# A change to a kernel

A Trainium2 kernel in raw Bass. Each change is traced through the code before it is run; then its result is given, and at the end why.

## The inputs

From the reference program:

~~~python
D_MODEL = 2048
BATCH = 1
SEQ = 256
DEPTH = 2
CHUNK = 64
EPS = 1e-6
RET_HEADS = 8
RET_DK = 128
RET_DV = 128
RET_QK_WIDTH = RET_HEADS * RET_DK
RET_WIDTH = RET_HEADS * RET_DV
LRU_WIDTH = D_MODEL // 2
LRU_BLOCKS = 8
LRU_BW = LRU_WIDTH // LRU_BLOCKS
CONV_WIDTH = 4
LRU_C = 8.0
HYB_IN = 2 * RET_QK_WIDTH + 2 * RET_WIDTH + 2 * LRU_WIDTH
HYB_OUT = RET_WIDTH + LRU_WIDTH
ROPE_BASE = 10000.0
ATT_HEADS = 32
ATT_KV = 4
ATT_GROUP = ATT_HEADS // ATT_KV
ATT_HD = 64
ATT_QKV = (ATT_HEADS + 2 * ATT_KV) * ATT_HD
WINDOW = 128
WIN_CHUNKS = WINDOW // CHUNK
FF = 4 * D_MODEL
N_EVEN = (DEPTH + 1) // 2
N_ODD = DEPTH // 2
kernel_name = 'hybrid_retention_rglru_swa_sink_trunk'
_drawn_inputs = setup_inputs
def setup_inputs(seed: int = 0) -> dict:
    key = jax.random.key(seed)
    ks = jax.random.split(key, 20)
    f32 = jnp.float32
    nrm = lambda k, shape, scale: jax.random.normal(k, shape, f32) * scale
    u = jax.random.uniform(ks[10], (N_EVEN, LRU_WIDTH), f32, 0.9, 0.999)
    a0 = u ** (1.0 / LRU_C)
    lam = jnp.log(a0) - jnp.log1p(-a0)
    return {
        'x': nrm(ks[0], (BATCH, SEQ, D_MODEL), 1.0),
        'norm_mix_w': 1.0 + nrm(ks[1], (DEPTH, D_MODEL), 0.02),
        'norm_mlp_w': 1.0 + nrm(ks[2], (DEPTH, D_MODEL), 0.02),
        'final_norm_w': 1.0 + nrm(ks[3], (D_MODEL,), 0.02),
        'hyb_w_in': nrm(ks[4], (N_EVEN, D_MODEL, HYB_IN), D_MODEL ** -0.5),
        'ret_norm_w': 1.0 + nrm(ks[5], (N_EVEN, RET_WIDTH), 0.02),
        'lru_conv_w': nrm(ks[6], (N_EVEN, CONV_WIDTH, LRU_WIDTH), CONV_WIDTH ** -0.5),
        'lru_conv_b': nrm(ks[7], (N_EVEN, LRU_WIDTH), 0.01),
        'lru_w_a': nrm(ks[8], (N_EVEN, LRU_BLOCKS, LRU_BW, LRU_BW), LRU_BW ** -0.5),
        'lru_b_a': nrm(ks[9], (N_EVEN, LRU_WIDTH), 0.01),
        'lru_w_x': nrm(ks[11], (N_EVEN, LRU_BLOCKS, LRU_BW, LRU_BW), LRU_BW ** -0.5),
        'lru_b_x': nrm(ks[12], (N_EVEN, LRU_WIDTH), 0.01),
        'lru_lambda': lam,
        'hyb_w_out': nrm(ks[13], (N_EVEN, HYB_OUT, D_MODEL), HYB_OUT ** -0.5),
        'attn_w_qkv': nrm(ks[14], (N_ODD, D_MODEL, ATT_QKV), D_MODEL ** -0.5),
        'attn_sinks': nrm(ks[15], (N_ODD, ATT_HEADS), 0.5),
        'attn_w_out': nrm(ks[16], (N_ODD, ATT_HEADS * ATT_HD, D_MODEL), (ATT_HEADS * ATT_HD) ** -0.5),
        'mlp_w_up': nrm(ks[17], (DEPTH, D_MODEL, FF), D_MODEL ** -0.5),
        'mlp_w_down': nrm(ks[18], (DEPTH, FF, D_MODEL), FF ** -0.5),
    }
def setup_inputs(seed=0):
    import zlib
    import numpy as np
    out = dict(_drawn_inputs(seed))
    spreads = {}
    factors = {'norm_mix_w': 2.779,
     'final_norm_w': 8.704,
     'ret_norm_w': 6.304,
     'lru_conv_b': 3.024,
     'lru_b_a': 64.0,
     'lru_b_x': 64.0,
     'attn_sinks': 64.0,
     'norm_mlp_w': 8.0}
    for name, (base, spread) in spreads.items():
        noise = np.random.default_rng([zlib.crc32(name.encode()), seed]).standard_normal(out[name].shape)
        drawn = base * np.exp(spread * noise) if base else spread * noise
        out[name] = __import__('jax').numpy.asarray(drawn.astype(out[name].dtype))
    for name, factor in factors.items():
        out[name] = (out[name] * factor).astype(out[name].dtype)
    return out
~~~

## The kernel

This version passes the check below. Parts that the changes do not touch are left out, as marked.

~~~python
from contextlib import ExitStack
import numpy as np
import concourse.bass as bass
from concourse import mybir
from concourse.alu_op_type import AluOpType as ALU
ACT = mybir.ActivationFunctionType
F32 = mybir.dt.float32
F32R = mybir.dt.float32r
AX_X = mybir.AxisListType.X
P = 128
QUAD = 32
QUADRANTS = P // QUAD
D_MODEL = 2048
SEQ = 256
TT = SEQ // P
KT = D_MODEL // P
NB = 512
COLS = D_MODEL // NB
# ... lines 19 to 21 left out
EPS = 1e-6
RET_HEADS = 8
RET_DK = 128
# ... lines 25 to 33 left out
PAIRS = GROUP // 2
# ... lines 35 to 37 left out
UNITS = 4
HALVES = 8
RING = 4
AHEAD = 4
MIX_IN = [("xb", 0), ("gate", 0), ("q", 0), ("k", 0), ("v", 0), ("g", 0),
          ("xb", 1), ("gate", 1), ("q", 1), ("k", 1), ("v", 1), ("g", 1)]
MIX_COL = {"q": 0, "k": 2, "v": 4, "g": 6, "xb": 8, "gate": 10}
# ... lines 45 to 51 left out
BLOCKS = (MIX_IN + RESIDUAL + mlp_blocks("res")
          + [("kv", 0)] + [("aq", g) for g in range(KV)] + RESIDUAL + mlp_blocks("fin"))
NBLK = len(BLOCKS)
# ... lines 55 to 76 left out
def piece(b, k):
    for first in (b, b - 1):
        if first in WOVEN:
            d, h = WOVEN_ORDER[HALVES * (b - first) + k]
# ... lines 81 to 86 left out
def lru_steps(b, k):
    return [(LRU_IN_SLOT[b - d], d * HALVES + k) for d in (1, 0) if b - d in LRU_IN_SLOT]
ATT_LATE = 1
def total(kinds, each):
    out = [0]
    for kind, _ in BLOCKS:
        out.append(out[-1] + (each if kind in kinds else 0))
# ... lines 94 to 100 stand in the diff
N_MOVED = total(TURNED - DIRECT, 2)
N_SPLIT = total(SPLIT, 2)
def out_at(kind, b):
# ... lines 104 to 109 stand in the diff
    def plus(self, start, per):
        return start if self.i is None else self.i * per + start
    def halves(self, n):
        return self.plus(self.b * HALVES + n, PERIOD * HALVES)
    def count(self, table, at, more=0):
        x = self.b + at
        per = table[x + PERIOD] - table[x] if self.i is not None else 0
        return self.plus(table[x] + more, per)
def run_slots(engine, body):
    def line(first, last):
        for b in range(first, last):
            body(Slot(b))
# ... lines 122 to 132 left out
def rope_table():
    half = RET_DK // 2
# ... lines 135 to 143 left out
def build(nc, t):
    ctx = ExitStack()
    with ctx:
        def sb(name, shape, dt=F32):
            return ctx.enter_context(nc.sbuf_tensor(name, shape, dt))
        def sem(name):
            return ctx.enter_context(nc.semaphore(name))
        raw = sb("raw", [P, UNITS, KT // UNITS, NB])
        w_hi = sb("w_hi", [P, RING, 2, NB], F32R)
        w_lo = sb("w_lo", [P, RING, 2, NB], F32R)
        a_hi = sb("a_hi", [P, KT, SEQ], F32R)
        a_lo = sb("a_lo", [P, KT, SEQ], F32R)
        b_hi = sb("b_hi", [P, KT, SEQ], F32R)
        b_lo = sb("b_lo", [P, KT, SEQ], F32R)
        x = sb("x", [P, TT, D_MODEL])
        stage = sb("stage", [P, TT, NB])
        turn = sb("turn", [P, TT, NB])
        junk = sb("junk", [P, NB])
        ident = sb("ident", [P, P])
        rope = sb("rope", [P, TT, RET_DK])
        vec_rows = sb("vec_rows", [P, 2, P])
        vecs = sb("vecs", [P, 136])
        sums = sb("sums", [P, 5, TT, COLS])
        ms = sb("ms", [P, 5, TT])
# ... lines 168 to 173 stand in the diff
        def take(*shape):
            n = int(np.prod(shape))
            at = place["at"]
            place["at"] = at + n
            assert place["at"] <= AREA, (place["at"], AREA)
# ... lines 179 to 186 left out
        xb_t = take(LG, TAPS - 1 + SEQ)
# ... lines 188 to 206 left out
        qq_t = take(PAIRS, SEQ)
# ... lines 208 to 214 left out
        den = take(TT, GROUP)
        den_s = take(TT, GROUP)
        den_i = take(TT, GROUP)
        final_w = take(D_MODEL)
        acc = ctx.enter_context(nc.psum_tensor("acc", [P, 2, TT, NB], F32))
# ... lines 220 to 225 stand in the diff
        zeros_done = sem("zeros_done")
        ident_loaded = sem("ident_loaded")
        norm0_loaded = sem("norm0_loaded")
        vecs_loaded = sem("vecs_loaded")
        rope_loaded = sem("rope_loaded")
# ... lines 231 to 234 left out
        raw_loaded = [sem(f"raw_loaded{q}") for q in range(UNITS)]
        hi_ready = sem("hi_ready")
        lo_ready = sem("lo_ready")
        half_used = sem("half_used")
        evac_act = sem("evac_act")
        evac_dve = sem("evac_dve")
# ... lines 241 to 243 left out
        turned = sem("turned")
        turned_hi = sem("turned_hi")
        turned_out = sem("turned_out")
        summed = sem("summed")
        ms_ready = sem("ms_ready")
        rms_ready = sem("rms_ready")
# ... lines 250 to 290 left out
        tile_done = sem("tile_done")
        y_act = sem("y_act")
        y_dve = sem("y_dve")
        stored = sem("stored")
# ... lines 295 to 297 left out
        def vec(c):
            return vecs[:, c:c + 1]
# ... lines 300 to 302 left out
        def stationary(b):
            from_b = (MIX_OUT0 <= b < MLP0 or ATT_OUT0 <= b < MLP1
                      or BLOCKS[b][0] == "down" or (b >= MLP0 and BLOCKS[b][0] in ("res", "fin")))
            return (b_hi, b_lo) if from_b else (a_hi, a_lo)
        def target(b):
            kind, j = BLOCKS[b]
            if kind == "up":
                return b_hi, b_lo, COLS * j, None
# ... lines 311 to 333 stand in the diff
            def load(slot, view):
                for q in range(UNITS):
# ... lines 336 to 343 stand in the diff
                    load_first(lambda g, d: w_in[MIX_COL[kind] + j, g])
                else:
                    load(Slot(b), lambda g, d: w_in[MIX_COL[kind] + j, g])
            w_out = units(t["hyb_w_out"][0])
            for j in range(COLS):
                load(Slot(MIX_OUT0 + j), lambda g, d: w_out[j + d, g])
            def load_mlp(layer, first):
                up = units(t["mlp_w_up"][layer])
                down = t["mlp_w_down"][layer].rearrange(
                    "(c g k p) (j n) -> c j g p k n", p=P, k=KT // UNITS, g=UNITS, n=NB)
                with sp.Fori(0, CHUNKS - 1) as c:
                    for j in range(COLS):
                        load(Slot(first + j, c), lambda g, d: up[c * COLS + j + d, g])
# ... lines 357 to 359 left out
                for j in range(COLS):
                    load(Slot(first + PERIOD * c + j), lambda g, d: up[c * COLS + j + d, g])
                for j in range(COLS):
                    load(Slot(first + PERIOD * c + COLS + j), lambda g, d: down[c, j + d, g])
            load_mlp(0, MLP0)
            w_qkv = units(t["attn_w_qkv"][0])
            qkv = [KV] + list(range(KV))
            for n in range(len(qkv)):
                load(Slot(QKV0 + n), lambda g, d: w_qkv[qkv[n + d], g])
            w_att = units(t["attn_w_out"][0])
            for j in range(COLS):
                load(Slot(ATT_OUT0 + j), lambda g, d: w_att[j + d, g])
# ... lines 372 to 384 stand in the diff
            pool.wait_ge(x_loaded[1], 16)
            rows = [("norm_mlp_w", 0, KT), ("norm_mix_w", 1, 2 * KT), ("norm_mlp_w", 1, 3 * KT)]
            for name, layer, r0 in rows:
                pool.dma_start(vec_rows[r0:r0 + KT, 0, :],
                               t[name][layer].rearrange("(k p) -> k p", p=P)).then_inc(vecs_loaded, 16)
# ... lines 390 to 396 left out
            def load_gate_w(half):
# ... lines 398 to 403 left out
            pool.wait_ge(x_loaded[COLS - 1], 16)
# ... lines 405 to 407 left out
            def link(ins):
                links[0] += 1
                ins.then_inc(pool_chain, 1)
                pool.wait_ge(pool_chain, links[0])
            for n in range(LRU_BLOCKS):
# ... lines 413 to 417 left out
                pool.wait_ge(turned_out, INIT_HALVES + N_TURNED[1 + 6 * (n // LG) + 1])
# ... lines 419 to 423 left out
                nc.gpsimd.tensor_tensor(gel2[:, :], gel[:, :], g, ALU.mult).then_inc(poly_done, 1)
                pool.wait_ge(gelsig_done, n + 1)
                nc.gpsimd.tensor_tensor(gel2[:, :], gel[:, :], g, ALU.mult).then_inc(gelu_done, 1)
            pool.wait_ge(turned_out, INIT_HALVES + N_TURNED[MIX_OUT0])
# ... lines 428 to 431 left out
        def _(act):
            def cut_hi(slot, n):
                d, h = divmod(n, HALVES)
                if slot.b * HALVES + n >= NBLK * HALVES:
                    return
                if slot.i is None and slot.b == 0 and d == 0:
                    act.wait_ge((raw_loaded if h % 2 else raw_first)[h // 2], 16)
                elif h % 2 == 0:
                    act.wait_ge(raw_loaded[h // 2], slot.plus(16 * (slot.b + d + 1), 16 * PERIOD))
                if slot.b * HALVES + n >= RING:
                    act.wait_ge(half_used, slot.halves(n - RING + 1))
                nc.scalar.activation(w_hi[:, h % RING], raw[:, h // 2, 2 * (h % 2):2 * (h % 2) + 2, :],
                                     ACT.Copy).then_inc(hi_ready, 1)
            def turned_parts(hi, kt, scale, n_turned, n_banks, by_quadrant=False):
                act.wait_ge(turned, n_turned)
                src = (turn if by_quadrant else bank)[:, n_banks, :].rearrange("p (k s) -> p k s", k=2)
                if scale is None:
                    nc.scalar.activation(hi[:, kt:kt + 2, :], src, ACT.Copy).then_inc(turned_hi, 1)
                else:
                    nc.scalar.activation(hi[:, kt, :], src[:, 0, :], ACT.Copy, scale=vec(scale))
                    nc.scalar.activation(hi[:, kt + 1, :], src[:, 1, :], ACT.Copy,
                                         scale=vec(scale + 1)).then_inc(turned_hi, 1)
            def square_sums(norm, j):
                for tt in range(TT):
                    if (norm, j, tt) == (0, 0, 0):
                        act.wait_ge(zeros_done, ZEROS_GROUPS)
                    else:
                        act.wait_ge(summed, TT * (COLS * norm + j) + tt)
                    nc.scalar.activation(junk[:, :], x[:, tt, j * NB:(j + 1) * NB], ACT.Square,
                                         accum_out=sums[:, norm, tt, j:j + 1]).then_inc(summed, 1)
# ... lines 462 to 464 left out
            def leave(slot, kind, j):
# ... lines 466 to 471 left out
                for tt in range(TT):
                    src = acc[:, b % 2, tt, :]
                    s = rinv[:, norm, tt:tt + 1]
                    if kind == "g":
                        nc.scalar.activation(sig_g[:, tt, :], src, ACT.Sigmoid, scale=s).then_inc(sig_g_done, 1)
                    if kind == "v":
                        ins = nc.scalar.activation(v_tok[:, tt, :], src, ACT.Copy, scale=s)
                    elif kind == "kv":
                        nc.scalar.activation(v_att[:, tt, :], src[:, KV * HD:], ACT.Copy, scale=s)
                        ins = nc.scalar.activation(
# ... lines 482 to 484 left out
                    else:
                        ins = nc.scalar.activation(stage[:, tt, :], src, ACT.Relu if kind == "up" else ACT.Copy, scale=s)
                    ins.then_inc(evac_act, 1)
                if kind == "up":
                    for tt in range(TT):
                        act.wait_ge(evac_act, slot.count(N_EVAC_ACT, -1, tt + 1))
                        nc.scalar.activation(stage[:, tt, :], stage[:, tt, :], ACT.Square).then_inc(squared, 1)
            def lru(n, step):
                if step == 5:
                    act.wait_ge(gates_done, n + 1)
                    act.wait_ge(soft_ready, 1)
                    for m, col in enumerate((V_BA, V_BX)):
                        nc.scalar.activation(ri[:, m, :], bank[:, 3, m * SEQ:(m + 1) * SEQ], ACT.Sigmoid,
                                             bias=vec(col + n)).then_inc(sig_done, 1)
                    act.wait_ge(poly_done, n + 1)
                    nc.scalar.activation(gel[:, :], gel2[:, :], ACT.Sigmoid, scale=GELU_2C).then_inc(gelsig_done, 1)
                if step == 6:
                    act.wait_ge(sig_done, 2 * n + 1)
                    nc.scalar.activation(a_lru[:, :], ri[:, 0, :], ACT.Exp,
                                         scale=soft[:, 6, n:n + 1]).then_inc(a_done, 1)
                    nc.scalar.activation(th[:, :], ri[:, 0, :], ACT.Tanh,
                                         scale=soft[:, 7, n:n + 1]).then_inc(th_done, 1)
                if step == 7:
                    act.wait_ge(th_safe, n + 1)
                    nc.scalar.activation(th[:, :], th[:, :], ACT.Sqrt).then_inc(root_done, 1)
                if step == 9:
                    act.wait_ge(lru_done, n + 1)
                    nc.scalar.activation(b_hi[:, 8 + n, :], h_lru[:, :], ACT.Copy).then_inc(lru_hi, 1)
            def retention(half, k):
                if k == 4:
                    act.wait_ge(ret_out, half + 1)
                    for tt in range(TT):
                        nc.scalar.activation(o_tok[:, tt, :], bank[:, tt, :], ACT.Copy).then_inc(ret_evac, 1)
                if k == 6:
                    act.wait_ge(ret_ms_ready, half + 1)
                    nc.scalar.activation(ret_ms[:, :], ret_ms[:, :], ACT.Sqrt).then_inc(ret_rms_ready, 1)
            def attention(g, k):
                for tt in range(TT) if k == 3 else ():
                    n = TT * g + tt
                    act.wait_ge(max_done, n + 1)
                    for h in range(GROUP):
                        s = bank[:, 2 - 2 * tt + h // PAIRS, P * (h % PAIRS):P * (h % PAIRS) + P]
                        nc.scalar.activation(probs[:, tt, h, :], s, ACT.Exp, scale=SCALE,
                                             bias=neg_m[:, tt, h:h + 1], accum_out=den[:, tt, h:h + 1])
                    nc.scalar.activation(den_s[:, tt, :], den_s[:, tt, :], ACT.Exp).then_inc(exp_done, 1)
                for tt in range(TT) if k == 6 + ATT_LATE else ():
                    act.wait_ge(att_done, TT * g + tt + 1)
                    nc.scalar.activation(b_hi[:, PAIRS * g:PAIRS * (g + 1), tt * P:(tt + 1) * P],
                                         bank[:, 2 - 2 * tt, :].rearrange("p (q s) -> p q s", q=PAIRS),
                                         ACT.Copy).then_inc(att_hi, 1)
            def post(slot, k):
# ... lines 536 to 541 left out
                if k == 1 + late(b) and kind in ("res", "fin"):
                    act.wait_ge(evac_dve, slot.count(N_EVAC_DVE, 0))
                    square_sums(next_norm(b), j)
                if kind in SPLIT and k == out_at(kind, b):
                    hi, _, kt, scale = target(b)
                    for m in range(2):
                        turned_parts(hi, kt + 2 * m, None if scale is None else scale + 2 * m,
# ... lines 549 to 556 stand in the diff
            act.wait_ge(table_loaded, 1)
            def x_part(j, m):
                turned_parts(a_hi, COLS * j + 2 * m, COLS * j + 2 * m, 2 * j + m + 1, 2 * (j % 2) + m)
# ... lines 560 to 568 stand in the diff
            def first_slot(k):
                if k in (0, 2):
                    x_parts(2 + k // 2)
                if 3 <= k < 3 + COLS:
                    square_sums(0, k - 3)
                if k == 7:
                    root(0)
            def body(slot):
                for k in range(HALVES):
# ... lines 578 to 581 left out
                    if slot.i is None and b == 1 and k == 6:
                        act.wait_ge(vecs_ready, 2)
                        act.wait_ge(soft_abs, 1)
                        nc.scalar.activation(soft[:, 1, :], soft[:, 0, :], ACT.Exp, scale=-1.0).then_inc(soft_exp, 1)
                    if slot.i is None and b - 1 >= 0 and b - 1 < NBLK:
# ... lines 587 to 589 left out
                        if kind == "v":
                            retention(j, k)
                        if kind == "aq":
                            attention(j, k)
                    cut_hi(slot, AHEAD + k)
# ... lines 595 to 606 stand in the diff
                    xs = x[:, tt, j * NB:(j + 1) * NB]
                    nc.scalar.activation(xs, xs, ACT.Copy, scale=rinv[:, 4, tt:tt + 1]).then_inc(y_act, 1)
        @block.vector
        def _(dve):
            links = [0]
            def link(ins):
                links[0] += 1
                ins.then_inc(chain, 1)
                dve.wait_ge(chain, links[0])
            def cut_lo(slot, n):
                h = n % HALVES
                if slot.b * HALVES + n >= NBLK * HALVES:
                    return
                dve.wait_ge(hi_ready, slot.halves(n + 1))
                nc.vector.tensor_tensor(w_lo[:, h % RING], raw[:, h // 2, 2 * (h % 2):2 * (h % 2) + 2, :],
                                        w_hi[:, h % RING].bitcast(F32), ALU.subtract).then_inc(lo_ready, 1)
            def turned_parts(hi, lo, kt, scale, n_split, n_banks, by_quadrant=False):
                dve.wait_ge(turned_hi, n_split)
                src = (turn if by_quadrant else bank)[:, n_banks, :].rearrange("p (k s) -> p k s", k=2)
                if scale is None:
                    nc.vector.tensor_tensor(lo[:, kt:kt + 2, :], src, hi[:, kt:kt + 2, :].bitcast(F32),
                                            ALU.subtract).then_inc(turned_out, 1)
                else:
                    for e in range(2):
                        ins = nc.vector.scalar_tensor_tensor(
                            lo[:, kt + e, :], src[:, e, :], vec(scale + e), hi[:, kt + e, :].bitcast(F32),
                            ALU.mult, ALU.subtract)
                    ins.then_inc(turned_out, 1)
            def mean_square(norm, n_sums):
                dve.wait_ge(summed, n_sums)
                link(nc.vector.tensor_reduce(ms[:, norm, :], sums[:, norm, :, :], AX_X, ALU.add))
                nc.vector.tensor_scalar(ms[:, norm, :], ms[:, norm, :], 1.0 / D_MODEL, EPS,
                                        ALU.mult, ALU.add).then_inc(ms_ready, 1)
            def weigh(j):
                dve.wait_ge(final_loaded, 16)
                for tt in range(TT):
                    dve.wait_ge(summed, N_SUMS[NBLK - COLS + j] + TT * COLS + tt + 1)
                    xs = x[:, tt, j * NB:(j + 1) * NB]
                    nc.vector.tensor_tensor(xs, xs, final_w[:, j * NB:(j + 1) * NB], ALU.mult).then_inc(weighted, 1)
            def inverse(norm):
                dve.wait_ge(rms_ready, norm + 1)
                nc.vector.reciprocal(rinv[:, norm, :], rms[:, norm, :]).then_inc(rinv_ready, 1)
            def rotate():
                s = stage[:, :, :].rearrange("p t (h two d) -> p t h two d", h=HG, two=2)
                o = turn[:, :, :].rearrange("p t (h two d) -> p t h two d", h=HG, two=2)
                half = RET_DK // 2
# ... lines 653 to 662 left out
                nc.vector.tensor_tensor(y2, y2, tmp[:, 1], ALU.add).then_inc(rotated, 1)
# ... lines 664 to 681 left out
            def lru(n, step):
                xb = xb_t[:, n % LG, :]
                if step == 2:
                    link(nc.vector.tensor_scalar(xc[:, :], xb[:, 0:SEQ], vec(V_CONV + n), vec(V_CB + n),
                                                 ALU.mult, ALU.add))
                    for tap in range(1, TAPS):
                        ins = nc.vector.scalar_tensor_tensor(
# ... lines 689 to 732 left out
            def attention(g, k):
# ... lines 734 to 763 left out
                for tt in range(TT) if k == 6 + ATT_LATE else ():
                    dve.wait_ge(att_hi, TT * g + tt + 1)
                    to = slice(PAIRS * g, PAIRS * (g + 1)), slice(tt * P, (tt + 1) * P)
# ... lines 767 to 769 left out
            def turn_quadrants(slot, k, kind, j):
# ... lines 771 to 777 left out
                if k == min(at) and kind == "res":
                    dve.wait_ge(evac_dve, slot.count(N_EVAC_DVE, 0))
# ... lines 780 to 788 left out
                done = sum(n for tick, n in at.items() if tick < k)
                for n in range(done, done + at[k]):
                    a, f = divmod(n, QUADRANTS)
                    ins = nc.vector.transpose(dst[f * QUAD:(f + 1) * QUAD, :, :, a, :],
                                              src[a * QUAD:(a + 1) * QUAD, :, :, f, :])
                if k == max(at):
                    ins.then_inc(turned_out if kind in DIRECT else turned, 2)
# ... lines 796 to 798 left out
            def post(slot, k):
# ... lines 800 to 803 left out
                if k == late(b) and kind in ("res", "down", "fin"):
                    dve.wait_ge(half_used, slot.halves(late(b)))
                    for tt in range(TT):
                        xs = x[:, tt, j * NB:(j + 1) * NB]
                        nc.vector.tensor_tensor(xs, xs, acc[:, b % 2, tt, :], ALU.add).then_inc(evac_dve, 1)
                if k == 1 + late(b):
# ... lines 810 to 813 left out
                    if kind == "g":
                        for tt in range(TT):
                            dve.wait_ge(evac_act, slot.count(N_EVAC_ACT, -1, tt + 1))
                            link(nc.vector.tensor_tensor(turn[:, tt, :], stage[:, tt, :], sig_g[:, tt, :], ALU.mult))
                            nc.vector.tensor_tensor(turn[:, tt, :], turn[:, tt, :], o_tok[:, tt, :],
                                                    ALU.mult).then_inc(gated, 1)
# ... lines 820 to 827 left out
                if kind in TURNED and k == out_at(kind, b):
                    for m in range(2):
                        if kind in SPLIT:
                            hi, lo, kt, scale = target(b)
                            turned_parts(hi, lo, kt + 2 * m, None if scale is None else scale + 2 * m,
                                         slot.count(N_SPLIT, -1, INIT_HALVES + m + 1), m, kind in BY_QUADRANT)
                        elif kind in PLAIN:
                            dve.wait_ge(turned, slot.count(N_MOVED, -1, INIT_HALVES + m + 1))
                            nc.vector.tensor_copy(plain_target(kind, j)(m),
                                                  bank[:, m, :].rearrange("p (k s) -> p k s", k=2)
                                                  ).then_inc(turned_out, 1)
                if k == 3 + late(b) and kind == "fin" and j < COLS - 1:
                    weigh(j)
                if k == 3 and kind == "res" and j == COLS - 1:
                    mean_square(next_norm(b), slot.count(N_SUMS, 0, TT * COLS))
                if k == 5 and kind == "res" and j == COLS - 1:
                    inverse(next_norm(b))
            nc.vector.memset(junk[:, :], 0.0).then_inc(junk_zeroed, 1)
            dve.wait_ge(vecs_turned, 1)
            nc.vector.tensor_copy(vecs[:, 0:KT], bank[:, 3, 0:KT]).then_inc(vecs_ready, 1)
            dve.wait_ge(vecs_ready, 1)
            def x_part(j, m):
                turned_parts(a_hi, a_lo, COLS * j + 2 * m, COLS * j + 2 * m, 2 * j + m + 1, 2 * (j % 2) + m)
# ... lines 851 to 859 stand in the diff
            def first_slot(k):
                if k in (0, 2):
                    x_parts(2 + k // 2)
                if k == 5:
                    dve.wait_ge(vecs_turned, 2)
                    nc.vector.tensor_copy(vecs[:, KT:136], bank[:, 2, KT:136]).then_inc(vecs_ready, 1)
                if k == 7:
                    mean_square(0, TT * COLS)
            def body(slot):
                for k in range(HALVES):
# ... lines 870 to 879 left out
                    if slot.i is None and b - 1 >= 0 and b - 1 < NBLK:
                        kind, j = BLOCKS[b - 1]
                        if kind == "v":
                            retention(j, k)
                        for n, step in lru_steps(b, k):
                            lru(n, step)
                        if kind == "aq":
                            attention(j, k)
# ... lines 888 to 902 stand in the diff
                dve.wait_ge(weighted, TT * (COLS - 1))
                ys = x[:, tt, NB:2 * NB]
                nc.vector.tensor_scalar(ys, ys, r, None, ALU.mult).then_inc(y_dve, 1)
                nc.vector.scalar_tensor_tensor(xs, xs, r, final_w[:, last], ALU.mult, ALU.mult).then_inc(y_dve, 1)
        @block.tensor
        def _(pe):
            def products(slot, k):
                b, h = piece(slot.b, k)
                hi, lo = stationary(b)
                pe.wait_ge(lo_ready, slot.halves(k + 1))
                for e in range(2):
                    kt = 4 * row_groups(b)[h // 2] + 2 * (h % 2) + e
                    wh, wl = w_hi[:, k % RING, e, :], w_lo[:, k % RING, e, :]
                    first, last = h == 0 and e == 0, h == HALVES - 1 and e == 1
                    for tt in range(TT):
                        xh, xl = (s[:, kt, tt * P:(tt + 1) * P] for s in (hi, lo))
                        a = acc[:, b % 2, tt, :]
                        nc.tensor.matmul(a, xh, wh, start=first, stop=False)
# ... lines 921 to 932 stand in the diff
                            wh, wl = w_hi[:, k % RING, e, :], w_lo[:, k % RING, e, :]
                            a = acc[:, b % 2, tt, :]
                            last = k == HALVES - 1 and e == 1
# ... lines 936 to 942 stand in the diff
                        for tt in range(TT):
                            c = (2 * m + e) * P
                            ins = nc.tensor.transpose(
                                bank[:, banks + m, e * SEQ + tt * P:e * SEQ + (tt + 1) * P],
                                src[:, tt, c:c + P], ident[:, :])
                    ins.then_inc(turned, 1)
            def post(slot):
# ... lines 950 to 965 left out
                pe.wait_ge(turned_out, slot.count(N_TURNED, -1, INIT_HALVES))
# ... lines 967 to 977 left out
            def ret_score(half, h):
                if h == 0:
                    pe.wait_ge(turned_out, INIT_HALVES + N_TURNED[4 + 6 * half])
                    pe.wait_ge(sig_done, 2 * (LG * (half + 1) - 1))
                if h >= 2:
                    pe.wait_ge(ret_decayed, HG * half + h - 1)
# ... lines 984 to 987 left out
            def ret_value(half, h):
                if h == 0:
                    pe.wait_ge(evac_act, N_EVAC_ACT[5 + 6 * half])
                pe.wait_ge(ret_decayed, HG * half + h + 1)
# ... lines 992 to 995 left out
                ins = nc.tensor.matmul(bank[:, 1, c], p[:, 2 * P:], v_tok[:, 1, c], start=False, stop=True)
                if h == HG - 1:
                    ins.then_inc(ret_out, 1)
# ... lines 999 to 1003 left out
            def att_scores(g, tt):
                if tt == 0:
# ... lines 1006 to 1008 left out
                    pe.wait_ge(turned_out, INIT_HALVES + N_TURNED[QKV0 + 2 + g])
                for q in range(PAIRS):
                    for e in range(2):
                        for n in (2 * tt, 2 * tt + 1):
# ... lines 1013 to 1015 left out
                            ins = nc.tensor.matmul(
# ... lines 1017 to 1020 left out
                ins.then_inc(scores_done, 1)
            def att_turn(g, tt):
                pe.wait_ge(probs_ready, TT * g + tt + 1)
                for h in range(GROUP):
                    ins = nc.tensor.transpose(
                        bank[:, 2 - 2 * tt + h // PAIRS, P * (h % PAIRS):P * (h % PAIRS) + P],
                        probs[:, tt, h, :], ident[:, :])
                ins.then_inc(probs_turned, 1)
            def att_value(g, tt):
                pe.wait_ge(values_ready, 1)
                pe.wait_ge(probs_t_ready, TT * g + tt + 1)
                o = bank[:, 2 - 2 * tt, :].rearrange("p (q s) -> p q s", q=PAIRS)
                for n in (2 * tt, 2 * tt + 1):
                    v = v_att[:, tt, :] if n % 2 else v_even[:, n // 2, :]
                    qs = slice((n % 2) * CHUNK, (n % 2 + 1) * CHUNK)
                    for e in range(2):
                        ins = nc.tensor.matmul(
                            o[e * HD:(e + 1) * HD, :, qs], v[:, g * HD:(g + 1) * HD],
                            probs_t[:, tt, PAIRS * e:PAIRS * (e + 1), qs], start=True, stop=True)
                ins.then_inc(att_done, 1)
            def attention(g, k):
                for what, tt in {1: [(att_scores, 0)], 2: [(att_scores, 1)],
                                 4 + ATT_LATE: [(att_turn, 0), (att_turn, 1)],
                                 5 + ATT_LATE: [(att_value, 0), (att_value, 1)]}.get(k, []):
# ... lines 1045 to 1063 stand in the diff
                    if BLOCKS[b - 2][0] in BY_ACT:
                        pe.wait_ge(evac_act, slot.count(N_EVAC_ACT, -1))
                    else:
                        pe.wait_ge(evac_dve, slot.count(N_EVAC_DVE, -1))
# ... lines 1068 to 1074 stand in the diff
                    if b == ATT_OUT0 and k == 0:
                        pe.wait_ge(att_lo, TT * (KV - 1))
                    if b - 1 == ATT_OUT0 and k == 0:
                        pe.wait_ge(att_lo, TT * KV)
                    if b in WOVEN and k == HALVES - 2:
                        if BLOCKS[b - 1][0] in BY_ACT:
                            pe.wait_ge(evac_act, slot.count(N_EVAC_ACT, 0))
                        else:
# ... lines 1083 to 1089 stand in the diff
                    if b == 0 and k == 5:
                        pe.wait_ge(vecs_loaded, 144)
                        pe.wait_ge(turned_out, INIT_HALVES)
                        nc.tensor.transpose(bank[:, 2, 0:4 * KT], vec_rows[0:4 * KT, 0, :], ident[0:4 * KT, 0:4 * KT])
                        nc.tensor.transpose(bank[:, 2, 4 * KT:136], vec_rows[0:72, 1, :],
                                            ident[0:72, 0:72]).then_inc(vecs_turned, 1)
                    if b == 0 and k in X_TURN_AT:
                        j = X_TURN_AT[k]
                        pe.wait_ge(x_loaded[j], 16)
                        if j == 1:
                            pe.wait_ge(vecs_ready, 1)
                        else:
                            pe.wait_ge(turned_out, 2 * (j - 1))
# ... lines 1103 to 1132 left out
~~~

## The check

Each version is built for the chip and then run in the instruction-level simulator with its race detector on. The run must end, and the outputs must be finite and agree with the reference within bounds. A version can fail by a data race, a semaphore race, a deadlock, NaN or inf, wrong values, a read of memory that it has not written, or a refusal by the build. The simulator fills memory that was never written with NaN and refuses most reads of bytes that still belong to an earlier tile. The race detector takes semaphore waits and drains, with what follows from them, as order. Queue order serves between TensorE's matmuls and transposes, except in the row-tile case below; on another engine it does not order a compute instruction's write after an earlier compute instruction's read, whatever the distance. It also counts as data races, when nothing orders them, two engines on one PSUM bank and 32-partition quadrant, reads included; two matmuls from different row tiles of one tiling mode into one bank and quadrant; and two Pool instructions in which different Q7 cores both read or both write the same 16 partitions, the cores being counted from each operand's start partition. A wait on an engine's compute instruction covers its earlier compute instructions. Most reads of SBUF or PSUM bytes last written under another tensor's name are refused, padding included.

## Change 1, to the kernel above

~~~diff
--- before.py
+++ after.py
@@ -94,7 +94,7 @@
     return out
 INIT_HALVES = 2 * COLS
 X_TURN_AT = {0: 1, 1: 2, 3: 3}
-ZEROS_GROUPS = 3
+ZEROS_GROUPS = 2
 N_EVAC_ACT = total(BY_ACT, TT)
 N_EVAC_DVE = total({"res", "down", "fin"}, TT)
 N_TURNED = total(TURNED, 2)
@@ -104,6 +104,7 @@
     return (max(QUADRANTS_AT[kind]) if kind in BY_QUADRANT else TURN_AT[kind]) + 1 + late(b)
 N_SQUARED = total({"up"}, TT)
 N_SUMS = total({"res", "fin"}, TT)
+SUMMED_FIRST = N_SUMS[NBLK - 1] + TT * COLS
 class Slot:
     def __init__(self, b, i=None):
         self.b, self.i = b, i
@@ -168,6 +169,7 @@
         rms = sb("rms", [P, 5, TT])
         rinv = sb("rinv", [P, 5, TT])
         soft = sb("soft", [P, 8, LRU_BLOCKS])
+        last_sum = sb("last_sum", [P, 1])
         AREA = 12300
         area = sb("area", [P, AREA])
         place = {"at": 0}
@@ -220,6 +222,12 @@
         bank = ctx.enter_context(nc.psum_tensor("bank", [P, 4, NB], F32))
         x_loaded = [sem(f"x_loaded{j}") for j in range(COLS)]
         x_first = sem("x_first")
+        raw_second = sem("raw_second")
+        x_turned = sem("x_turned")
+        x_hi = sem("x_hi")
+        x_lo = sem("x_lo")
+        hi_first = sem("hi_first")
+        lo_first = sem("lo_first")
         raw_first = [sem(f"raw_first{q}") for q in range(UNITS)]
         table_loaded = sem("table_loaded")
         junk_zeroed = sem("junk_zeroed")
@@ -311,23 +319,23 @@
             if kind == "g":
                 return b_hi, b_lo, HG * j, V_RET + HG * j
             return a_hi, a_lo, COLS * j, V_NORM[next_norm(b)] + COLS * j
+        def units(w):
+            return w.rearrange("(g k p) (c n) -> c g p k n", p=P, k=KT // UNITS, n=NB)
         block = ctx.enter_context(nc.Block())
         @block.sync
         def _(sp):
             x_dram = t["x"].rearrange("a (t p) d -> p (a t) d", p=P)
-            sp.dma_start(ident[:, :], t["ident"]).then_inc(ident_loaded, 16)
             def load_x(c0, c1, signal):
                 sp.dma_start(x[:, :, c0:c1], x_dram[:, :, c0:c1]).then_inc(signal, 16)
             def load_first(view):
+                load_x(0, NB // 2, x_first)
+                load_x(NB // 2, NB, x_loaded[0])
                 for q in range(UNITS):
                     w = view(q, 0)
-                    if q == 0:
-                        load_x(0, NB // 2, x_first)
-                    elif q > 1:
+                    if q > 1:
                         load_x(q * NB, (q + 1) * NB, x_loaded[q])
-                    sp.dma_start(raw[:, q, 0:2], w[:, 0:2]).then_inc(raw_first[q], 16)
-                    if q == 0:
-                        load_x(NB // 2, NB, x_loaded[0])
+                    if q > 0:
+                        sp.dma_start(raw[:, q, 0:2], w[:, 0:2]).then_inc(raw_first[q], 16)
                     sp.dma_start(raw[:, q, 2:4], w[:, 2:4]).then_inc(raw_loaded[q], 16)
                     if q == 0:
                         load_x(NB, 2 * NB, x_loaded[1])
@@ -336,8 +344,6 @@
                     b, k = piece(slot.b, 2 * q)
                     sp.wait_ge(lo_ready, slot.halves(2 * q + 2 - HALVES))
                     sp.dma_start(raw[:, q], view(row_groups(b)[k // 2], b - slot.b)).then_inc(raw_loaded[q], 16)
-            def units(w):
-                return w.rearrange("(g k p) (c n) -> c g p k n", p=P, k=KT // UNITS, n=NB)
             w_in = units(t["hyb_w_in"][0])
             for b, (kind, j) in enumerate(MIX_IN):
                 if b == 0:
@@ -372,13 +378,15 @@
             load_mlp(1, MLP1)
             y_dram = t["out"].rearrange("a (t p) d -> p (a t) d", p=P)
             half = D_MODEL // 2
-            for tt in range(TT):
-                for m in range(2):
-                    sp.wait_ge(y_act, 2 * tt + m + 1)
-                    sp.wait_ge(y_dve, 2 * tt + m + 1)
-                    sp.dma_start(y_dram[:, tt, m * half:(m + 1) * half],
-                                 x[:, tt, m * half:(m + 1) * half]).then_inc(stored, 16)
-            sp.wait_ge(stored, 16 * 2 * TT)
+            for m in range(2):
+                sp.wait_ge(y_act, m + 1)
+                sp.wait_ge(y_dve, m + 1)
+                sp.dma_start(y_dram[:, 0, m * half:(m + 1) * half],
+                             x[:, 0, m * half:(m + 1) * half]).then_inc(stored, 16)
+            for j, scaled, n in ((1, y_dve, 3), (0, y_act, 3), (3, y_dve, 4), (2, y_act, 4)):
+                sp.wait_ge(scaled, n)
+                sp.dma_start(y_dram[:, 1, j * NB:(j + 1) * NB], x[:, 1, j * NB:(j + 1) * NB]).then_inc(stored, 16)
+            sp.wait_ge(stored, 16 * 6)
         @block.gpsimd
         def _(pool):
             nc.gpsimd.memset(xb_t[:, :, 0:TAPS - 1], 0.0).then_inc(zeroed, 1)
@@ -549,8 +557,12 @@
                                      slot.count(N_MOVED, -1, INIT_HALVES + m + 1), m, kind in BY_QUADRANT)
                 if k == 4 and kind == "res" and j == COLS - 1:
                     root(next_norm(b))
+            w0 = units(t["hyb_w_in"][0])[MIX_COL[MIX_IN[0][0]], 0]
+            act.dma_start(ident[:, :], t["ident"]).then_inc(ident_loaded, 16)
             act.dma_start(vec_rows[0:KT, 0, :],
                           t["norm_mix_w"][0].rearrange("(k p) -> k p", p=P)).then_inc(norm0_loaded, 16)
+            act.dma_start(raw[:, 0, 0:1], w0[:, 0:1]).then_inc(raw_first[0], 16)
+            act.dma_start(raw[:, 0, 1:2], w0[:, 1:2]).then_inc(raw_second, 16)
             act.wait_ge(zeroed, 1)
             nc.scalar.activation(soft[:, 0, 0:TAPS - 1], xb_t[:, 0, 0:TAPS - 1], ACT.Square).then_inc(table_loaded, 1)
             act.wait_ge(vecs_ready, 1)
@@ -560,9 +572,17 @@
             def x_parts(j):
                 for m in range(2):
                     x_part(j, m)
-            for m in range(2):
-                x_part(0, m)
-                cut_hi(Slot(0), m)
+            def first_half():
+                for e in range(2):
+                    act.wait_ge((x_turned, turned)[e], 1)
+                    nc.scalar.activation(a_hi[:, e, :], bank[:, 2 * e, 0:SEQ], ACT.Copy,
+                                         scale=vec(e)).then_inc((x_hi, turned_hi)[e], 1)
+                    act.wait_ge((raw_first[0], raw_second)[e], 16)
+                    nc.scalar.activation(w_hi[:, 0, e, :], raw[:, 0, e, :],
+                                         ACT.Copy).then_inc((hi_first, hi_ready)[e], 1)
+            first_half()
+            x_part(0, 1)
+            cut_hi(Slot(0), 1)
             cut_hi(Slot(0), 2)
             x_parts(1)
             cut_hi(Slot(0), 3)
@@ -595,12 +615,20 @@
             run_slots(act, body)
             last = slice((COLS - 1) * NB, COLS * NB)
             for tt in range(TT):
-                act.wait_ge(evac_dve, N_EVAC_DVE[NBLK - 1] + tt + 1)
-                act.wait_ge(summed, N_SUMS[NBLK - 1] + TT * COLS + tt)
-                nc.scalar.activation(junk[:, :], x[:, tt, last], ACT.Square,
-                                     accum_out=sums[:, 4, tt, COLS - 1:COLS]).then_inc(summed, 1)
+                if tt < TT - 1:
+                    parts = [(tt + 1, slice(0, NB), last_sum)]
+                else:
+                    parts = [(tt + 1, slice(0, NB // 2), sums[:, 4, tt, COLS - 1:COLS]),
+                             (tt + 2, slice(NB // 2, NB), last_sum)]
+                for n, cols, to in parts:
+                    act.wait_ge(evac_dve, N_EVAC_DVE[NBLK - 1] + n)
+                    act.wait_ge(summed, SUMMED_FIRST + n - 1)
+                    nc.scalar.activation(junk[:, cols], x[:, tt, last][:, cols], ACT.Square,
+                                         accum_out=to[:, 0:1]).then_inc(summed, 1)
                 act.wait_ge(ms_ready, 5 + tt)
-                nc.scalar.activation(rms[:, 4, tt:tt + 1], ms[:, 4, tt:tt + 1], ACT.Sqrt).then_inc(rms_ready, 1)
+                act.wait_ge(summed, SUMMED_FIRST + n)
+                nc.scalar.activation(rms[:, 4, tt:tt + 1], last_sum[:, 0:1], ACT.Sqrt, scale=1.0 / D_MODEL,
+                                     bias=ms[:, 4, tt:tt + 1]).then_inc(rms_ready, 1)
                 act.wait_ge(rinv_ready, 5 + tt)
                 act.wait_ge(weighted, TT * (COLS - 1))
                 for j in (0, 2):
@@ -851,9 +879,18 @@
             def x_parts(j):
                 for m in range(2):
                     x_part(j, m)
-            for m in range(2):
-                x_part(0, m)
-                cut_lo(Slot(0), m)
+            def first_half():
+                for e in range(2):
+                    dve.wait_ge((x_hi, turned_hi)[e], 1)
+                    nc.vector.scalar_tensor_tensor(
+                        a_lo[:, e, :], bank[:, 2 * e, 0:SEQ], vec(e), a_hi[:, e, :].bitcast(F32),
+                        ALU.mult, ALU.subtract).then_inc((x_lo, turned_out)[e], 1)
+                    dve.wait_ge((hi_first, hi_ready)[e], 1)
+                    nc.vector.tensor_tensor(w_lo[:, 0, e, :], raw[:, 0, e, :], w_hi[:, 0, e, :].bitcast(F32),
+                                            ALU.subtract).then_inc((lo_first, lo_ready)[e], 1)
+            first_half()
+            x_part(0, 1)
+            cut_lo(Slot(0), 1)
             cut_lo(Slot(0), 2)
             x_parts(1)
             cut_lo(Slot(0), 3)
@@ -888,15 +925,28 @@
                     cut_lo(slot, AHEAD + k)
             run_slots(dve, body)
             last = slice((COLS - 1) * NB, COLS * NB)
+            dve.wait_ge(summed, SUMMED_FIRST)
+            link(nc.vector.tensor_reduce(ms[:, 4, :], sums[:, 4, :, 0:COLS - 1], AX_X, ALU.add))
+            nc.vector.tensor_scalar(ms[:, 4, :], ms[:, 4, :], 1.0 / D_MODEL, EPS,
+                                    ALU.mult, ALU.add).then_inc(ms_ready, 1)
             for tt in range(TT):
                 r = rinv[:, 4, tt:tt + 1]
                 xs = x[:, tt, last]
+                done = acc[:, (NBLK - 1) % 2, tt, :]
                 dve.wait_ge(tile_done, tt + 1)
-                nc.vector.tensor_tensor(xs, xs, acc[:, (NBLK - 1) % 2, tt, :], ALU.add).then_inc(evac_dve, 1)
-                dve.wait_ge(summed, N_SUMS[NBLK - 1] + TT * COLS + tt + 1)
-                link(nc.vector.tensor_reduce(ms[:, 4, tt:tt + 1], sums[:, 4, tt, :], AX_X, ALU.add))
-                nc.vector.tensor_scalar(ms[:, 4, tt:tt + 1], ms[:, 4, tt:tt + 1], 1.0 / D_MODEL, EPS,
-                                        ALU.mult, ALU.add).then_inc(ms_ready, 1)
+                if tt < TT - 1:
+                    nc.vector.tensor_tensor(xs, xs, done, ALU.add).then_inc(evac_dve, 1)
+                else:
+                    left, right = slice(0, NB // 2), slice(NB // 2, NB)
+                    nc.vector.tensor_tensor(xs[:, left], xs[:, left], done[:, left], ALU.add).then_inc(evac_dve, 1)
+                    link(nc.vector.tensor_tensor(xs[:, right], xs[:, right], done[:, right], ALU.add))
+                    dve.wait_ge(tile_done, tt + 2)
+                    nc.vector.tensor_tensor(xs[:, right], xs[:, right], bank[:, 0, left], ALU.add).then_inc(evac_dve, 1)
+                    dve.wait_ge(ms_ready, 5)
+                    dve.wait_ge(summed, SUMMED_FIRST + tt + 1)
+                    m = ms[:, 4, tt:tt + 1]
+                    nc.vector.scalar_tensor_tensor(m, sums[:, 4, tt, COLS - 1:COLS], 1.0 / D_MODEL, m,
+                                                   ALU.mult, ALU.add).then_inc(ms_ready, 1)
                 dve.wait_ge(rms_ready, 5 + tt)
                 nc.vector.reciprocal(r, rms[:, 4, tt:tt + 1]).then_inc(rinv_ready, 1)
                 dve.wait_ge(rinv_ready, 5 + tt)
@@ -921,12 +971,47 @@
                         nc.tensor.matmul(a, xh, wl, start=False, stop=False)
                         ins = nc.tensor.matmul(a, xl, wh, start=False, stop=last)
                 ins.then_inc(half_used, 1)
+            def first_products():
+                for e in range(2):
+                    wh, wl = w_hi[:, 0, e, :], w_lo[:, 0, e, :]
+                    pe.wait_ge((x_hi, turned_hi)[e], 1)
+                    pe.wait_ge((hi_first, hi_ready)[e], 1)
+                    for tt in range(TT):
+                        a, xh = acc[:, 0, tt, :], a_hi[:, e, tt * P:(tt + 1) * P]
+                        nc.tensor.matmul(a, xh, wh, start=e == 0, stop=False)
+                    if e == 0:
+                        pe.wait_ge(x_loaded[0], 16)
+                        turn_block(x[:, :, 0:NB], 0, (1,))
+                    pe.wait_ge((lo_first, lo_ready)[e], 1)
+                    for tt in range(TT):
+                        a, xh = acc[:, 0, tt, :], a_hi[:, e, tt * P:(tt + 1) * P]
+                        nc.tensor.matmul(a, xh, wl, start=False, stop=False)
+                    pe.wait_ge((x_lo, turned_out)[e], 1)
+                    for tt in range(TT):
+                        a, xl = acc[:, 0, tt, :], a_lo[:, e, tt * P:(tt + 1) * P]
+                        ins = nc.tensor.matmul(a, xl, wh, start=False, stop=False)
+                ins.then_inc(half_used, 1)
+            def last_half(b, tt):
+                k = HALVES - 1
+                for c in range(2):
+                    a = bank[:, 0, 0:NB // 2] if c else acc[:, b % 2, tt, 0:NB // 2]
+                    for e in range(2):
+                        kt = 4 * (k // 2) + 2 * (k % 2) + e
+                        xh, xl = (s[:, kt, tt * P:(tt + 1) * P] for s in (b_hi, b_lo))
+                        wh, wl = (w[:, k % RING, e, c * NB // 2:(c + 1) * NB // 2] for w in (w_hi, w_lo))
+                        nc.tensor.matmul(a, xh, wh, start=c == 1 and e == 0, stop=False)
+                        nc.tensor.matmul(a, xh, wl, start=False, stop=False)
+                        ins = nc.tensor.matmul(a, xl, wh, start=False, stop=e == 1)
+                    ins.then_inc(tile_done, 1)
             def last_products(slot):
                 b = slot.b
                 for tt in range(TT):
                     for k in range(HALVES - RING, HALVES):
                         if tt == 0:
                             pe.wait_ge(lo_ready, slot.halves(k + 1))
+                        if tt == TT - 1 and k == HALVES - 1:
+                            last_half(b, tt)
+                            break
                         for e in range(2):
                             kt = 4 * (k // 2) + 2 * (k % 2) + e
                             xh, xl = (s[:, kt, tt * P:(tt + 1) * P] for s in (b_hi, b_lo))
@@ -936,7 +1021,8 @@
                             nc.tensor.matmul(a, xh, wh, start=False, stop=False)
                             nc.tensor.matmul(a, xh, wl, start=False, stop=False)
                             ins = nc.tensor.matmul(a, xl, wh, start=False, stop=last)
-                    ins.then_inc(tile_done, 1)
+                    if tt < TT - 1:
+                        ins.then_inc(tile_done, 1)
             def turn_block(src, banks, parts=(0, 1)):
                 for m in parts:
                     for e in range(2):
@@ -1045,19 +1131,20 @@
                     what(g, tt)
             def zeros(n):
                 for _ in range(n):
-                    ins = nc.tensor.matmul(acc[:, 1, 1, 0:SEQ], junk[:, 0:P], junk[:, 0:SEQ], start=True, stop=True)
+                    ins = nc.tensor.matmul(acc[:, 1, 1, 0:P], junk[:, 0:P], junk[:, 0:P], start=True, stop=True)
                 ins.then_inc(zeros_done, 1)
             pe.wait_ge(junk_zeroed, 1)
-            zeros(3)
+            zeros(5)
             pe.wait_ge(ident_loaded, 16)
             pe.wait_ge(norm0_loaded, 16)
             nc.tensor.transpose(bank[:, 3, 0:KT], vec_rows[0:KT, 0, :], ident[0:KT, 0:KT]).then_inc(vecs_turned, 1)
             pe.wait_ge(x_first, 16)
-            turn_block(x[:, :, 0:NB], 0, (0,))
+            for e in range(2):
+                for tt in range(TT):
+                    ins = nc.tensor.transpose(bank[:, 2 * e, tt * P:(tt + 1) * P], x[:, tt, e * P:(e + 1) * P],
+                                              ident[:, :])
+                ins.then_inc((x_turned, turned)[e], 1)
             zeros(2)
-            pe.wait_ge(x_loaded[0], 16)
-            turn_block(x[:, :, 0:NB], 0, (1,))
-            zeros(3)
             def body(slot):
                 b = slot.b
                 if b >= 2:
@@ -1068,7 +1155,7 @@
                 if b in STATIONARY_STARTS:
                     pe.wait_ge(turned_out, slot.count(N_TURNED, -1, INIT_HALVES))
                 for k in range(HALVES):
-                    if b == 0:
+                    if b == 0 and k > 0:
                         pe.wait_ge(turned_out, k + 1)
                     if b == MIX_OUT0 and k in LRU_BEFORE:
                         pe.wait_ge(lru_lo, LRU_BEFORE[k])
@@ -1083,7 +1170,9 @@
                             pe.wait_ge(evac_dve, slot.count(N_EVAC_DVE, 0))
                     if b - 1 in STATIONARY_STARTS and k == 0:
                         pe.wait_ge(turned_out, slot.count(N_TURNED, -1, INIT_HALVES))
-                    if b < NBLK - 1 or k < HALVES - RING:
+                    if b == 0 and k == 0:
+                        first_products()
+                    elif b < NBLK - 1 or k < HALVES - RING:
                         products(slot, k)
                     elif k == HALVES - RING:
                         last_products(slot)
~~~

### Trace

1. Hunks in order.
- ZEROS_GROUPS goes 3 to 2; SUMMED_FIRST is new; `last_sum` [P,1] is new SBUF; six new semaphores.
- `units` moves outward; the `ident` DMA moves from SP to ACT; the x loads are reordered; raw[:,0,0:2] becomes two ACT DMAs on raw_first[0] and raw_second.
- The output store becomes 2 halves for tt=0 and 4 blocks for tt=1, on `stored`.
- ACT and DVE `first_half` replace x_part(0,0) and cut 0, with banks 0 and 2.
- ACT and DVE tails: split squares, ms precomputed, Sqrt with scale and bias.
- PE: `first_products`, `last_half` (acc and bank 0), smaller zeros, first transposes to banks 0 and 2.

2. Space. The named buffers come to raw 32768, w 32768, a and b 65536 in all, x 16384, stage, turn and junk 10240, ident, rope and vec_rows 2560. That is 160256. Vecs, sums, ms, rms, rinv, soft and last_sum add 1084, and the area adds 49200, giving 210540 bytes. Rounding a few small buffers to 32 bytes does not use the remaining 2,300 or so.

3. First loads. Does anyone wait on a semaphore whose DMA disappeared? raw_first[0] now comes from ACT's raw[:,0,0:1], raw_second from 1:2, and `if q > 0` keeps raw_first[1..3]. cut_hi n=1 has h=1 and waits raw_loaded[0] >= 16, from SP's raw[:,0,2:4]. n=8 waits 32; that second DMA waits lo_ready >= 8+0+2-8 = 2, after both halves of unit 0 were cut. The view `w0` is block MIX_COL["xb"]=8, group 0, the same as view(0,0). x_first and x_loaded[0] cover columns 0:256 and 256:512. All fed.

4. PE opening. `zeros(5)` and `zeros(2)` raise zeros_done to 2, which equals ZEROS_GROUPS, so ACT's first write of junk follows every PE read of it. The transposes for e=0 write bank 0 columns 0:256 and raise x_turned to 1; those for e=1 write bank 2 and raise turned to 1. DVE's vecs copy reads bank 3, untouched here.

5. first_half counts. ACT e=0: x_turned 1, writes a_hi kt 0, x_hi 1; raw_first[0], writes w_hi[0,0], hi_first 1. e=1: turned 1, turned_hi 1; raw_second, hi_ready 1. DVE e=0: x_hi, hi_first, giving x_lo 1 and lo_first 1. e=1: turned_hi 1, hi_ready 1, giving turned_out 1 and lo_ready 1. x_part(0,1) then wants turned >= 2, reads bank 1 and gives turned_hi 2 and turned_out 2. The old totals hold. Scale columns vec(0) and vec(1) match the old scale and scale+1.

6. Can first_products block? PE e=0 waits x_hi and hi_first, starts acc[0,tt], waits x_loaded[0], turns part 1 into bank 1 (turned 2), then waits lo_first and x_lo. None needs e=1 work from PE. e=1 waits turned_hi, hi_ready, lo_ready and turned_out, all at 1. ACT needs turned 2 only after its first_half. No cycle. half_used rises to 1 once, as cut_hi n=4 expects. k=1 waits turned_out 2.

7. Bank reuse. Is bank 2 overwritten while a_lo kt 1 is being made? X_TURN_AT[0]=1 turns x block 1 into banks 2 and 3 after first_products, which passed turned_out >= 1; DVE's read of bank 2 was complete, and ACT's preceded it through turned_hi. Bank 3 is guarded by vecs_ready 1. Block 2 goes to banks 0 and 1 after turned_out >= 2, which covers DVE's earlier bank 0 read. While DVE reads bank 0, PE writes banks 2, 1 or acc and ACT reads bank 2. The interleaved transposes hit another bank, so by the Trainium skill's PSUM page their clearing of written bits does not reach acc.

8. Last products. tt=0 runs k=4..7, tile_done 1. tt=1 runs k=4..6, then last_half: kt 14, 15, ring slot 3. c=0 finishes acc[...,1,0:256], tile_done 2; c=1 puts the last contribution for columns 256:512 in bank[:,0,0:256] with start at e=0, tile_done 3. `ins` is not incremented again, since `if tt < TT - 1` excludes it. The acc right half gets no stop=True of its own; the Trainium skill's PSUM page says that on hardware the last flag has no observable effect and a synchronised read of a partial sum is allowed. Right half = acc through k=6 plus bank 0: complete.

9. Is bank 0 free then? The fin blocks use the stationary b_hi/b_lo produced by the last up blocks; the STATIONARY_STARTS wait on turned_out is a wait on a later DVE compute instruction, so it covers DVE's earlier bank 0 reads and the ACT reads that DVE had waited for through att_hi. The constant's members are left out, but the stationary data itself could not be read safely without that wait. fin is not a turned kind by `target`'s callers as printed.

10. DVE last tile. After tile_done 2 it reads acc tt=1 while PE writes bank 0 only. left gives evac +2; right is linked, then tile_done 3, then bank 0 is read with evac +3. The right-column read-after-write is closed by the link. One PSUM input each, legal.

11. Sums. SUMMED_FIRST counts all squares before the last block. ACT tt=0: waits evac +1 and summed +0, writes last_sum, summed +1. tt=1: evac +2, summed +1, writes sums[4,1,3], +2; evac +3, writes last_sum, +3. The Sqrt waits +1 and +3. Is last_sum rewritten over tt=0's Sqrt read? ACT waited rinv_ready 5, which DVE raised after rms_ready 5 from that Sqrt: closed. junk rewrites are ordered by summed waits.

12. ms. DVE waits SUMMED_FIRST, reduces three columns of both tt, linked, then ms_ready 5 (norms 0 to 3 gave 4). tt=1 waits ms_ready 5 and summed +2, adds left/D, ms_ready 6; ACT waits 5 then 6. rms = sqrt(last/D + ms) carries EPS once. sums[4,0,3], no longer written, is no longer read. [P,1] scale immediate and bias pointer are legal. DVE's final write to xs follows rms_ready, hence both squares and evac +3.

13. Stores. y_dve order is j=1, j=3 per tt; y_act j=0, j=2. tt=1: y_dve 3 is j=1, y_act 3 is j=0, y_dve 4 is j=3, y_act 4 is j=2. Six DMAs, 96. Matches.

14. Weighing. No count or ordering came out short. The riskiest new access is the bank 0 start in last_half with DVE's later read; tile_done 3 closes the read, and turned_out before the fin group closes the reuse. A small remainder lies in the left-out constants and in the unstopped right half. The forecast is a pass.

Verdict before the run: it passes the check (chance of passing: 88 in 100).

### Result

The version passed the check. It also gave the right result on a Trainium2 chip.

## Why change 1 passed

A near version failed with a data race:

~~~text
PsumBankConflict: PSUM bank conflict (core 0): Activation READ(bank) and the earlier DVE READ(bank) both use PSUM bank 4, partitions 0-31, and nothing orders them: the earlier instruction is DVE instruction #3 and engine Activation is only synchronized with DVE instructions through #2.
[cut]
~~~

From that version to this one:

~~~diff
--- before.py
+++ after.py
@@ -224,4 +224,5 @@
         x_first = sem("x_first")
         raw_second = sem("raw_second")
+        x_turned = sem("x_turned")
         x_hi = sem("x_hi")
         x_lo = sem("x_lo")
@@ -573,7 +574,7 @@
                     x_part(j, m)
             def first_half():
-                act.wait_ge(turned, 1)
                 for e in range(2):
-                    nc.scalar.activation(a_hi[:, e, :], bank[:, 0, e * SEQ:(e + 1) * SEQ], ACT.Copy,
+                    act.wait_ge((x_turned, turned)[e], 1)
+                    nc.scalar.activation(a_hi[:, e, :], bank[:, 2 * e, 0:SEQ], ACT.Copy,
                                          scale=vec(e)).then_inc((x_hi, turned_hi)[e], 1)
                     act.wait_ge((raw_first[0], raw_second)[e], 16)
@@ -883,5 +884,5 @@
                     dve.wait_ge((x_hi, turned_hi)[e], 1)
                     nc.vector.scalar_tensor_tensor(
-                        a_lo[:, e, :], bank[:, 0, e * SEQ:(e + 1) * SEQ], vec(e), a_hi[:, e, :].bitcast(F32),
+                        a_lo[:, e, :], bank[:, 2 * e, 0:SEQ], vec(e), a_hi[:, e, :].bitcast(F32),
                         ALU.mult, ALU.subtract).then_inc((x_lo, turned_out)[e], 1)
                     dve.wait_ge((hi_first, hi_ready)[e], 1)
@@ -1139,5 +1140,9 @@
             nc.tensor.transpose(bank[:, 3, 0:KT], vec_rows[0:KT, 0, :], ident[0:KT, 0:KT]).then_inc(vecs_turned, 1)
             pe.wait_ge(x_first, 16)
-            turn_block(x[:, :, 0:NB], 0, (0,))
+            for e in range(2):
+                for tt in range(TT):
+                    ins = nc.tensor.transpose(bank[:, 2 * e, tt * P:(tt + 1) * P], x[:, tt, e * P:(e + 1) * P],
+                                              ident[:, :])
+                ins.then_inc((x_turned, turned)[e], 1)
             zeros(2)
             def body(slot):
~~~

The weakest place is `first_half`, where ACT and DVE now overlap on freshly transposed x. After ACT's e=0 read raises `x_hi`, DVE starts its e=0 `scalar_tensor_tensor`. ACT goes on to e=1 without waiting for `x_lo`. In the near version both halves lay in `bank[:, 0, ...]`, at column `e * SEQ`, so ACT's e=1 read and DVE's e=0 read shared one bank. The message names Activation and DVE reads of `bank` in PSUM bank 4. `acc` fills four banks, so that is `bank[:, 0]`. The message gives no exact pair. The likely one is DVE e=0 against ACT e=1, with DVE instruction #2 the `vecs` copy that ACT's `vecs_ready` wait covers.

Here PE writes the halves to `bank[:, 2 * e, ...]` and signals `(x_turned, turned)[e]`. ACT e=1 then reads `bank[:, 2]` while DVE e=0 reads `bank[:, 0]`. Each DVE read follows ACT's read of the same bank through `x_hi` or `turned_hi`. Afterwards ACT moves to `bank[:, 1]` while DVE reads `bank[:, 2]`.

PE reuses bank 2 only after `first_products` has waited for `turned_out` at 1. It reuses bank 0 after `turned_out` at 2. The rule, reads against reads included, comes from the message and from the Trainium skill's PSUM page; disjoint columns do not help.

The trace in hindsight. The forecast was right. Step 7 decided it: "While DVE reads bank 0, PE writes banks 2, 1 or acc and ACT reads bank 2" closes the risk that failed the near version. Steps 5 and 6 supply its counts. Step 14 named the bank 0 start in `last_half` as the riskiest access; the near run shows the tightest place was `first_half`.

The space sum of 210540 bytes, the ring and semaphore counts, and the 96 for `stored` recount correctly. Step 9 rests on left-out lines: the members of `STATIONARY_STARTS` and the turned kinds. The pass in the checker and the right result on the chip settle the doubts of step 14 for this kernel: the bank 0 reuse and the right half of `acc` without `stop=True`.

To carry over. When a handoff between ACT and DVE is split into finer signals, list for each pair of steps that may overlap the PSUM bank and quadrant each engine touches, reads included. Halves in different columns of one bank still conflict.
